# A change to a kernel

A Trainium2 kernel in Tile. Each change is traced through the code before it is run; then its result is given, and at the end why.

## The inputs

From the reference program:

~~~python
D_MODEL = 1024
BATCH = 1
SEQ = 256
DEPTH = 2
HEAD_DIM = 64
BLOCK = 128
A_Q_HEADS = 8
A_KV_HEADS = 2
A_WINDOW = 128
B_Q_HEADS = 8
B_KV_HEADS = 2
CMP_LEN = 32
CMP_STRIDE = 16
CMP_HIDDEN = 128
SLC_LEN = 64
N_SLC = 16
N_LOCAL_SLC = 2
B_WINDOW = 512
D_FF = 2816
CONV_WIDTH = 3
ROPE_THETA = 10000.0
EPS = 1e-6
TINY = 1e-30
A_WIDTH = A_Q_HEADS * HEAD_DIM
A_KV_WIDTH = A_KV_HEADS * HEAD_DIM
B_WIDTH = B_Q_HEADS * HEAD_DIM
B_KV_WIDTH = B_KV_HEADS * HEAD_DIM
N_NSA_GATES = 3 * B_Q_HEADS
IN_SIZES = (A_WIDTH, A_KV_WIDTH, A_KV_WIDTH,
            B_WIDTH, B_KV_WIDTH, B_KV_WIDTH, B_KV_WIDTH, B_KV_WIDTH, B_KV_WIDTH, B_KV_WIDTH,
            N_NSA_GATES, D_MODEL, D_MODEL)
IN_COLS = sum(IN_SIZES)
kernel_name = 'hybrid_swa_sink_nsa_convffn'
_drawn_inputs = setup_inputs
def setup_inputs(seed: int = 0) -> dict:
    key = jax.random.key(seed)
    ks = jax.random.split(key, 20)
    f32 = jnp.float32
    def nrm(k, shape, scale):
        return scale * jax.random.normal(k, shape, f32)
    x = nrm(ks[0], (BATCH, SEQ, D_MODEL), 1.0)
    positions = jnp.broadcast_to(jnp.arange(SEQ, dtype=jnp.int32)[None, :], (BATCH, SEQ))
    return {
        'x': x,
        'positions': positions,
        'attn_pre_gain': 1.0 + nrm(ks[1], (DEPTH, D_MODEL), 0.05),
        'attn_post_gain': 1.0 + nrm(ks[2], (DEPTH, D_MODEL), 0.05),
        'ffn_pre_gain': 1.0 + nrm(ks[3], (DEPTH, D_MODEL), 0.05),
        'ffn_post_gain': 1.0 + nrm(ks[4], (DEPTH, D_MODEL), 0.05),
        'w_in': nrm(ks[5], (DEPTH, D_MODEL, IN_COLS), D_MODEL ** -0.5),
        'attn_sinks': nrm(ks[6], (DEPTH, A_Q_HEADS), 1.0),
        'cmp_pos_emb': nrm(ks[7], (DEPTH, 2, CMP_LEN, HEAD_DIM), 0.1),
        'cmp_w1': nrm(ks[8], (DEPTH, 2, CMP_LEN * HEAD_DIM, CMP_HIDDEN), (CMP_LEN * HEAD_DIM) ** -0.5),
        'cmp_b1': nrm(ks[9], (DEPTH, 2, CMP_HIDDEN), 0.01),
        'cmp_w2': nrm(ks[10], (DEPTH, 2, CMP_HIDDEN, HEAD_DIM), CMP_HIDDEN ** -0.5),
        'w_branch_a': nrm(ks[11], (DEPTH, A_WIDTH, D_MODEL), A_WIDTH ** -0.5),
        'w_branch_b': nrm(ks[12], (DEPTH, B_WIDTH, D_MODEL), B_WIDTH ** -0.5),
        'w_out': nrm(ks[13], (DEPTH, D_MODEL, D_MODEL), D_MODEL ** -0.5),
        'ffn_w_up': nrm(ks[14], (DEPTH, D_MODEL, 2 * D_FF), D_MODEL ** -0.5),
        'ffn_conv_w': nrm(ks[15], (DEPTH, CONV_WIDTH, 2 * D_FF), CONV_WIDTH ** -0.5),
        'ffn_conv_b': nrm(ks[16], (DEPTH, 2 * D_FF), 0.01),
        'ffn_w_down': nrm(ks[17], (DEPTH, D_FF, D_MODEL), D_FF ** -0.5),
    }
def setup_inputs(seed=0):
    import zlib
    import numpy as np
    out = dict(_drawn_inputs(seed))
    spreads = {}
    factors = {'cmp_b1': 5.087, 'ffn_conv_b': 4.811}
    for name, (base, spread) in spreads.items():
        noise = np.random.default_rng([zlib.crc32(name.encode()), seed]).standard_normal(out[name].shape)
        drawn = base * np.exp(spread * noise) if base else spread * noise
        out[name] = __import__('jax').numpy.asarray(drawn.astype(out[name].dtype))
    for name, factor in factors.items():
        out[name] = (out[name] * factor).astype(out[name].dtype)
    return out
~~~

## The kernel

This version passes the check below. Parts that the changes do not touch are left out, as marked.

~~~python
import heapq
import math
from contextlib import ExitStack
import concourse.bass as bass
import concourse.tile as tile
from concourse import mybir
from concourse._compat import with_exitstack
F32 = mybir.dt.float32
F32R = mybir.dt.float32r
I32 = mybir.dt.int32
AF = mybir.ActivationFunctionType
ALU = mybir.AluOpType
AX = mybir.AxisListType
P = 128
T = 256
D = 1024
KD = D // P
DEPTH = 2
DFF = 2816
NJ = DFF // P
EPS = 1e-6
TINY = 1e-30
BIG = 3.0e38
GUARD = 1.0e30
MAGIC = 12582912.0
QKV = 2048
SCALE = 64 ** -0.5
C_ID = 0
C_CAUSAL = 128
C_BAND = 384
C_CMP = 640
C_BD = 672
C_FREQ = 680
C_W = 712
R_GAIN, R_B1, R_POS = 0, 32, 36
R_CW, R_CB = 128, 392
R_N = 480
def r32(ap):
    return ap.bitcast(F32)
MANUAL = None
@with_exitstack
def tile_hybrid_trunk(
    ctx: ExitStack,
    tc: tile.TileContext,
    x, positions, attn_pre_gain, attn_post_gain, ffn_pre_gain, ffn_post_gain,
    w_in, attn_sinks, cmp_pos_emb, cmp_w1, cmp_b1, cmp_w2,
    w_branch_a, w_branch_b, w_out, ffn_w_up, ffn_conv_w, ffn_conv_b, ffn_w_down,
    consts, out,
):
    nc = tc.nc
    act, dve, pool, pe = nc.scalar, nc.vector, nc.gpsimd, nc.tensor
    cp = ctx.enter_context(tc.tile_pool(name="cp", bufs=1))
    wp = ctx.enter_context(tc.tile_pool(name="wp", bufs=4))
    ap_ = ctx.enter_context(tc.tile_pool(name="ap", bufs=1))
    sp = ctx.enter_context(tc.tile_pool(name="sp", bufs=4))
    ps = ctx.enter_context(tc.tile_pool(name="ps", bufs=2, space=bass.MemoryType.PSUM))
    if MANUAL:
        ctx.enter_context(tc.manual_schedule(engines=MANUAL))
    uid = [0]
    def nm(s):
        uid[0] += 1
        return f"{s}_{uid[0]}"
    def bank(tag):
        return ps.tile([P, 512], F32, tag=tag, name=nm(tag))
    def k4(dt=F32):
        return sp.tile([P, D], dt, tag="k4", bufs=3, name=nm("k4"))
    def k2(dt=F32):
        return sp.tile([P, 512], dt, tag="k2", bufs=9, name=nm("k2"))
    def k1(dt=F32):
        return sp.tile([P, T], dt, tag="k1", bufs=11, name=nm("k1"))
    def small(tag, w, bufs=4, dt=F32):
        return sp.tile([P, w], dt, tag=tag, bufs=bufs, name=nm(tag))
    def big8(tag, bufs):
        return ap_.tile([P, KD, T], F32R, tag=tag, bufs=bufs, name=nm(tag))
    def copy(dst, src, scale=1.0):
        act.activation(dst, src, AF.Copy, scale=scale)
    def sub(dst, a, b, eng=None):
        (eng or dve).tensor_tensor(dst, a, b, ALU.subtract)
    clock = [0]
    due = []
    def at(tick, fn):
        heapq.heappush(due, (tick, uid[0], fn))
        uid[0] += 1
    def later(n, fn):
        at(clock[0] + n, fn)
    def run_due():
        while due and due[0][0] <= clock[0]:
            heapq.heappop(due)[2]()
    def part(fn):
        fn()
        clock[0] += 1
        run_due()
    def idle(n):
        for _ in range(n):
            clock[0] += 1
            run_due()
    class Stream:
        def __init__(self):
            self.specs, self.made, self.used = [], [], 0
        def add(self, src, a, b, tag="w", eng=None, ahead=2):
            self.specs.append((src, a, b, tag, eng, ahead))
        def make(self):
# ... lines 103 to 108 left out
            st = wp.tile([P, a, b], F32, tag="st", bufs=4, name=nm("st"))
# ... lines 110 to 115 left out
            if tag == "w":
                hi = wp.tile([P, a, b], F32R, tag="wh", name=nm("wh"))
                lo = wp.tile([P, a, b], F32R, tag="wl", name=nm("wl"))
            elif tag in ("q8", "kB"):
                both = ap_.tile([P, 2, a, b], F32R, tag=tag, bufs=TAGS[tag], name=nm(tag))
                hi, lo = both[:, 0], both[:, 1]
            elif tag == "joint":
                both = wp.tile([P, a, 2, b], F32R, tag="wh", name=nm("wj"))
                hi, lo = both[:, :, 0], both[:, :, 1]
            else:
                hi = ap_.tile([P, a, b], F32R, tag=tag, bufs=TAGS[tag], name=nm(tag))
                lo = ap_.tile([P, a, b], F32R, tag=tag, bufs=TAGS[tag], name=nm(tag))
            copy(hi, st)
            sub(lo, st, r32(hi), eng)
            self.made.append((hi, lo, both))
        def next(self, a, b):
            while len(self.made) < len(self.specs) and len(self.made) <= self.used + self.specs[len(self.made)][5]:
                self.make()
            assert self.specs[self.used][1:3] == (a, b), (self.used, self.specs[self.used][1:3], (a, b))
            self.used += 1
            return self.made[self.used - 1]
    TAGS = {"kB": 1, "sg": 2, "q8": 3}
    W = Stream()
    IN_TILES = [(0, 512), (512, 512), (1536, 512), (2048, 280), (1024, 512), (2328, 384), (2712, 384), (3096, 512), (3608, 512)]
    def stream_layer(l):
        wi = w_in[l].rearrange("(k p) n -> p k n", p=P)
        n = 0
        for i, (c0, w) in enumerate(IN_TILES):
            for c in range(4):
                W.add(wi[:, 2 * c:2 * c + 2, c0:c0 + w], 2, w, eng=pool if (n % 4 == 3 and i > 1) else None,
                      ahead=0 if i == 1 and c < 2 else 2)
                n += 1
            if i == 5:
                for kd in range(2):
                    w1 = cmp_w1[l, kd].rearrange("(pr p) h -> p pr h", p=P)
                    for h in range(4):
                        W.add(w1[:, 4 * h:4 * h + 4, :], 4, P, "joint")
        for wb in (w_branch_a, w_branch_b):
            v = wb[l].rearrange("(k p) n -> p k n", p=P)
# ... lines 155 to 158 left out
        for k in range(8):
            W.add(wo[:, k:k + 1, :], 1, D, {2: "kB", 5: "sg"}.get(k, "w"), ahead=1 if k > 5 else 2)
        wu = ffn_w_up[l].rearrange("(k p) n -> p k n", p=P)
        wd = ffn_w_down[l].rearrange("(j p) n -> p j n", p=P)
        w0 = wu.rearrange("p k (h n) -> p k h n", h=2)[:, :, :, 0:256]
        for c in range(4):
            W.add(w0[:, 2 * c:2 * c + 2], 2, (2, 256), "q8" if c == 0 else "w", ahead=0)
        for j in range(2, NJ + LAG):
            if j < NJ:
                W.add(wu[:, :, j * P:(j + 1) * P], 8, P, ahead=0 if j < 3 else 2)
                W.add(wu[:, :, DFF + j * P:DFF + (j + 1) * P], 8, P, ahead=0 if j < 3 else 2)
            if j >= LAG:
                jj = j - LAG
                W.add(wd[:, jj:jj + 1, :], 1, D, "sg" if jj == NJ - 1 else "kB" if jj == NJ - 2 else "w")
    LAG = 2
    for l in range(DEPTH):
        stream_layer(l)
    X = cp.tile([P, 2, D], F32, name="X")
    xv = x[0].rearrange("(t p) d -> p t d", p=P)
    def gain_tile(which, l):
        g = ap_.tile([P, D], F32, tag="gain", bufs=2, name=nm("gain"))
        nc.sync.dma_start(g, which[l].partition_broadcast(P))
        return g
    cst = cp.tile([P, C_W], F32, name="cst")
# ... lines 183 to 186 left out
    def row_load(start, src):
        n = src.shape[0]
        i = 0
        while i < n:
            r = start + i
            c = min(n - i, P - r % P)
            act.dma_start(rows[r % P:r % P + c, r // P, :], src[i:i + c])
            i += c
    row_load(R_GAIN, attn_pre_gain.rearrange("l (k p) -> (l k) p", p=P))
    act.dma_start(cst[:, P:], consts[:, P:])
    pos_i = cp.tile([P, 2], I32, name="pos_i")
    act.dma_start(pos_i, positions[0].rearrange("(t p) -> p t", p=P), allow_slow_non_contiguous=True)
    sink = cp.tile([P, DEPTH, 8], F32, name="sink")
# ... lines 200 to 203 left out
    ident_r = cp.tile([P, P], F32R, name="ident_r")
# ... lines 205 to 210 left out
    nsink = cp.tile([P, DEPTH, 8], F32, name="nsink")
    neg_half = cp.tile([P, 1], F32, name="neg_half")
    pool.memset(neg_half, -0.5)
    vec = cp.tile([P, R_N], F32, name="vec")
    nc.sync.dma_start(X[:, 1, :], xv[:, 1, :])
    def load_vec(i0, i1):
        b = bank("T")
        w = min(R_N, i1 * P) - i0 * P
        for i in range(i0, i1):
            n = min(P, R_N - i * P)
            pe.transpose(b[:, (i - i0) * P:(i - i0) * P + n], rows[:n, i, :], ident[:n, :n])
        dve.tensor_copy(vec[:, i0 * P:i0 * P + w], b[:, :w])
    def cw(l, c, jj):
        o = R_CW + (l * 3 + c) * 44 + jj
        return vec[:, o:o + 1]
    def cb(l, jj):
        o = R_CB + l * 44 + jj
        return vec[:, o:o + 1]
    VT = [cp.tile([P, 17 * 64], F32R, name=f"VT{i}") for i in range(3)]
    for v in VT:
        pool.memset(r32(v), 0.0)
    tab = cp.tile([P, 4, 2, 64], F32, name="tab")
# ... lines 233 to 256 left out
    def rstd_of(s2):
        r = small("rstd", 1, 8)
        dve.tensor_scalar(r, s2[:, 0:1], s2[:, 1:2], EPS, ALU.add, ALU.add)
        pool.tensor_tensor(r, r, neg_half, ALU.pow)
        return r
    def mean_sq(halves):
        s2 = small("s2", 2, 6)
        j = k4()
        for n, h in enumerate(halves):
            act.activation(j[:, n * 512:(n + 1) * 512], h, AF.Square, scale=1.0 / 32.0, accum_out=s2[:, n:n + 1])
        return s2
    def halves(ap):
        return [ap[:, 0:512], ap[:, 512:1024]]
    def mm3(o, xh, xl, wh, wl, first, last):
        pe.matmul(o, xh, wh, start=first, stop=False, skip_group_check=True)
        pe.matmul(o, xh, wl, start=False, stop=False, skip_group_check=True)
        pe.matmul(o, xl, wh, start=False, stop=last, skip_group_check=True)
    def t4(src, dst_hi, dst_lo):
        b = bank("T")
        for k in range(4):
            pe.transpose(b[:, k * P:(k + 1) * P], src[:, k * P:(k + 1) * P], ident)
        bv = b.rearrange("p (k c) -> p k c", k=4)
        copy(dst_hi, bv)
        sub(dst_lo, bv, r32(dst_hi))
    def t8(src, pair, t):
        tk = slice(t * P, (t + 1) * P)
        for h in range(2):
            t4(src[:, h * 512:(h + 1) * 512], pair[0][:, h * 4:h * 4 + 4, tk], pair[1][:, h * 4:h * 4 + 4, tk])
    def post_norm(t, banks, gain):
        s2 = mean_sq(banks)
        g = [k2(), k2()]
        for n in range(2):
            dve.tensor_tensor(g[n], banks[n], gain[:, n * 512:(n + 1) * 512], ALU.mult)
        r = rstd_of(s2)
        for n in range(2):
            xs = X[:, t, n * 512:(n + 1) * 512]
            dve.scalar_tensor_tensor(xs, g[n], r, xs, ALU.mult, ALU.add)
    def pre_attn(t, pair, gain, rs, delay):
        xg = k4()
        for n in range(2):
            c = slice(n * 512, (n + 1) * 512)
            dve.tensor_tensor(xg[:, c], X[:, t, c], gain[:, c], ALU.mult)
        rs[t] = rstd_of(mean_sq(halves(X[:, t, :])))
        later(delay, lambda: t8(xg, pair, t))
    def pre_attn_first(t, pair, rs):
        tk = slice(t * P, (t + 1) * P)
        for h in range(2):
# ... lines 304 to 312 left out
        rs[t] = rstd_of(mean_sq(halves(X[:, t, :])))
    def attn_layer(l, xp, rs, gains, first):
        xh, xl = xp
        base = clock[0]
        SG = [ap_.tile([P, QKV], F32, tag="sg", bufs=2, name=nm("SG")) for _ in range(2)]
        done = set()
        def in_tile(i, tag, fin, tmajor=False):
# ... lines 320 to 322 left out
            def go(t, c):
                if c not in chs:
                    chs[c] = W.next(2, w)
                ch = chs[c]
                tk = slice(t * P, (t + 1) * P)
                for k in range(2):
                    kk = 2 * c + k
                    mm3(bk[t][:, :w], xh[:, kk, tk], xl[:, kk, tk], ch[0][:, k, :], ch[1][:, k, :], kk == 0, kk == 7)
                if c == 3:
                    fin(t, bk[t])
                if tmajor and t == 1 and c < 2:
                    W.make()
            order = [(t, c) for t in range(2) for c in range(4)] if tmajor else [(t, c) for c in range(4) for t in range(2)]
            for t, c in order:
                part(lambda: go(t, c))
        rq = [None, None]
        last_exp = [None]
        def heads(b, c0, n):
            return b[:, c0:c0 + n * 64].rearrange("p (h d) -> p h d", h=n)
        def rope(src, t, q, h):
            cs, sn = (tab[:, 0, t], tab[:, 1, t]) if q else (tab[:, 2, t], tab[:, 3, t])
            d = k2()[:, 0:h * 64].rearrange("p (h d) -> p h d", h=h)
            e = k2()[:, 0:h * 64].rearrange("p (h d) -> p h d", h=h)
            dve.scalar_tensor_tensor(d, src, rs[t], cs[:, None, :].to_broadcast([P, h, 64]), ALU.mult, ALU.mult)
            for a, b in ((0, 32), (32, 0)):
                dve.scalar_tensor_tensor(e[:, :, a:a + 32], src[:, :, b:b + 32], rs[t],
                                         sn[:, None, a:a + 32].to_broadcast([P, h, 32]), ALU.mult, ALU.mult)
            pool.tensor_tensor(d, d, e, ALU.add)
            return d
        def stack_T(stk, dst, key, n):
            def fn():
                b = bank("T")
                for h in range(4):
                    pe.transpose(b[:, h * P:(h + 1) * P].bitcast(F32R), stk[:, h * P:(h + 1) * P], ident_r)
                copy(dst, b.rearrange("p (h c) -> p h c", h=4) if n == 0 else b.rearrange("p (g s c) -> p g s c", g=2, s=2))
                done.add(key)
            return fn
        def q_rot(qT, t, h0, src, key, delay):
            d = rope(src, t, True, 4)
            stk = k2(F32R)
            sv = stk.rearrange("p (h a d) -> p h a d", h=4, a=2)
            copy(sv[:, :, 0, :], d)
            sub(sv[:, :, 1, :], d, r32(sv[:, :, 0, :]), pool)
            later(delay, stack_T(stk, qT[:, h0:h0 + 4, t * P:(t + 1) * P], key, 0))
        def q_raw(qT, t, h0, src, key, delay):
            if rq[t] is None:
                rq[t] = small("rq", 1)
                pool.tensor_scalar(rq[t], rs[t], -SCALE, None, ALU.mult)
            stk = k2(F32R)
            sv = stk.rearrange("p (h a d) -> p h a d", h=4, a=2)
            copy(sv[:, :, 0, :], src, scale=rq[t])
            dve.scalar_tensor_tensor(sv[:, :, 1, :], src, rq[t], r32(sv[:, :, 0, :]), ALU.mult, ALU.subtract)
            later(delay, stack_T(stk, qT[:, h0:h0 + 4, t * P:(t + 1) * P], key, 0))
        def k_rot(kT, t, src, key, delay):
            rk = rope(src, t, False, 2)
            stk = k2(F32R)
            sv = stk.rearrange("p (g s a d) -> p g s a d", g=2, s=2, a=2)
            kb = rk[:, :, None, :].to_broadcast([P, 2, 2, 64])
            copy(sv[:, :, 0], kb)
            sub(sv[:, :, 1], kb, r32(sv[:, :, 0]))
            later(delay, stack_T(stk, kT[:, :, :, t * P:(t + 1) * P], key, 1))
        def v_split(V, t, src, key):
            vb = V.rearrange("p (b d) -> p b d", d=64)
            vh, vl = vb[:, t * 8 + 1:t * 8 + 6:4, :], vb[:, t * 8 + 3:t * 8 + 8:4, :]
            copy(vh, src, scale=rs[t])
            dve.scalar_tensor_tensor(vl, src, rs[t], r32(vh), ALU.mult, ALU.subtract)
            done.add(key)
        qA, qB, qR = big8("q8", 3), big8("q8", 3), big8("q8", 3)
        kA = ap_.tile([P, 2, 2, T], F32R, tag="kA", name=nm("kA"))
        kB = ap_.tile([P, 2, 2, 2, T], F32R, tag="kB", name=nm("kB"))
        kS, kW = kB[:, 0], kB[:, 1]
        vA, vS, vW = VT
        OB = [[None, None], [None, None]]
        OT = [None, None]
        GE = [None, None]
        NS = [small("ns", 24, 2) for _ in range(2)]
        kvd = [[None, None], [None, None]]
        cc = {}
        def fin_a(t, b):
            q_rot(qA, t, 0, heads(b, 0, 4), ("qA", t, 0), 3)
            q_rot(qA, t, 4, heads(b, 256, 4), ("qA", t, 1), 4)
        def fin_b(t, b):
            k_rot(kA, t, heads(b, 0, 2), ("kA", t), 2)
            v_split(vA, t, heads(b, 128, 2), ("vA", t))
            q_rot(qB, t, 0, heads(b, 256, 4), ("qB", t, 0), 4)
            q_raw(qR, t, 0, heads(b, 256, 4), ("qR", t, 0), 5)
        def fin_c(t, b):
            q_rot(qB, t, 4, heads(b, 0, 4), ("qB", t, 1), 3)
            q_raw(qR, t, 4, heads(b, 0, 4), ("qR", t, 1), 4)
            for kd in range(2):
                kvd[t][kd] = k2()
                dv = kvd[t][kd][:, 0:256].rearrange("p (g a d) -> p g a d", g=2, a=2)
                src = heads(b, 256 + kd * 128, 2)
                copy(dv, src[:, :, None, :].to_broadcast([P, 2, 2, 64]), scale=rs[t])
            if t == 1:
                later(2, lambda: cmp_blocks(0))
                later(3, lambda: cmp_blocks(1))
        def fin_d(t, b):
            k_rot(kS, t, heads(b, 0, 2), ("kS", t), 2)
            v_split(vS, t, heads(b, 128, 2), ("vS", t))
            k_rot(kW, t, heads(b, 256, 2), ("kW", t), 3)
            v_split(vW, t, heads(b, 384, 2), ("vW", t))
        def fin_gate(i):
            c0, w = IN_TILES[i]
            def fin(t, b):
                if i == 3:
                    copy(NS[t], b[:, 0:24], scale=rs[t])
                    copy(SG[t][:, 0:256], b[:, 24:280], scale=rs[t])
                    ge = sp.tile([P, 8, 3], F32, tag="ge", bufs=2, name=nm("ge"))
                    act.activation(ge, NS[t].rearrange("p (h b) -> p h b", b=3), AF.Exp, scale=-1.0)
                    dve.tensor_scalar(ge, ge, 1.0, None, ALU.add)
                    GE[t] = ge
                else:
                    o = c0 - 2072
                    copy(SG[t][:, o:o + w], b[:, :w], scale=rs[t])
            return fin
        class Unit:
            def __init__(self, t, g, br, qT, qn, sets, mask):
                self.t, self.g, self.br, self.qT, self.qn, self.sets, self.mask = t, g, br, qT, qn, sets, mask
                self.ns, self.nk = len(sets), (t + 1) * P
            def scores(self):
                t, g, ns, nk = self.t, self.g, self.ns, self.nk
                assert (self.qn, t, g) in done
                assert all((n, i) in done for _, _, n, _ in self.sets for i in range(t + 1))
# ... lines 447 to 474 left out
            def probs_T(self):
# ... lines 476 to 491 left out
                for s in range(ns):
                    for kb in range(t + 1):
# ... lines 494 to 497 left out
                        copy(ph, b)
                        sub(pl, b, r32(ph))
                        self.ph.append((s, kb, ph, pl))
            def values(self):
# ... lines 502 to 506 left out
                for s, kb, ph, pl in self.ph:
                    V = self.sets[s][1]
                    for par in range(2):
                        c = slice(par * 256, par * 256 + 256)
                        v = []
                        for part_ in range(2):
                            blk = 1 + 2 * ((kb * 2 + g) * 2 + part_) - par
                            v.append(V[:, blk * 64:blk * 64 + P])
                        mm3_(ov, v, ph[:, c], pl[:, c], first)
                        first = False
                done.add(("O", self.br, t, g, self.sets[0][3]))
            def plan(self, tick):
                at(tick, self.scores)
                a = tick + self.d[0]
                at(a, self.probs_T)
                at(a + self.d[1], self.values)
                return a + self.d[1]
            d = (3, 2)
        def mm3_(o, w, ph, pl, first):
            pe.matmul(o, w[0], ph, start=first, stop=False, skip_group_check=True)
            pe.matmul(o, w[1], ph, start=False, stop=False, skip_group_check=True)
            pe.matmul(o, w[0], pl, start=False, stop=True, skip_group_check=True)
        def out_T(br, g):
            if OT[br] is None:
                OT[br] = big8("q8", 3)
            bv = OB[br][g].rearrange("p (k c) -> p k c", k=2)
            ho = OT[br][:, g * 2:g * 2 + 2, :]
            copy(ho, bv)
            sub(OT[br][:, 4 + g * 2:6 + g * 2, :], bv, r32(ho))
        def cmp_blocks(kd):
            M = ap_.tile([P, 8, 18, 5], F32R, tag="M", bufs=2, name=nm("M"))
            cc["M", kd] = M
            pool.memset(r32(M), 0.0)
            b = bank("T")
            for g in range(2):
                for t in range(2):
                    pe.transpose(b[:, (g * 2 + t) * P:(g * 2 + t + 1) * P], kvd[t][kd][:, g * P:(g + 1) * P], ident)
            bv = b.rearrange("p (g c pr two) -> p two pr g c", g=2, c=16, two=2)
            for par in range(2):
                rr = slice(par * 64, par * 64 + 64)
                for g in range(2):
                    ho = M[rr, :, 0:16, g]
                    copy(ho, bv[rr, par, :, g, :])
                    sub(M[rr, :, 0:16, 3 + g], bv[rr, par, :, g, :], r32(ho))
            o = R_POS + (l * 2 + kd) * 16
            pv = vec[:, o:o + 16].rearrange("p (h q) -> p q h", h=2)
            copy(M[:, :, 0:2, 2], pv)
            sub(M[:, :, 2:4, 2], pv, r32(M[:, :, 0:2, 2]))
        def cmp_w2_load(kd):
            w2 = small("w2", 64, 2)
            nc.sync.dma_start(w2, cmp_w2[l, kd])
            w2d = k1(F32R).rearrange("p (s a d) -> p s a d", s=2, a=2)
            w2b = w2[:, None, :].to_broadcast([P, 2, 64])
            copy(w2d[:, 0], w2b)
            sub(w2d[:, 1], w2b, r32(w2d[:, 0]))
            cc["w2", kd] = w2d
        def cmp_hidden(kd):
            M = cc["M", kd]
            hb = bank("S")
            for c in range(4):
                both = W.next(4, P)[2]
                for i in range(4):
                    pr = 4 * c + i
                    o = pr // 8
                    pe.matmul(hb[0:80, 0:256], M[:, pr % 8].rearrange("p c k -> p (c k)")[:, o * 5:o * 5 + 80], both[:, i].rearrange("p s h -> p (s h)"),
                              start=(pr == 0), stop=(pr == 15), skip_group_check=True)
            hv = k1()
            copy(hv[0:80, :], hb[0:80, 0:256])
            cc["hv", kd] = hv
            later(1, lambda: cmp_hidden_T(kd))
        def cmp_hidden_T(kd):
            hv = cc["hv", kd]
            tb = bank("T")
            for i in range(2):
                pe.transpose(tb[:, i * 80:(i + 1) * 80], hv[0:80, i * P:(i + 1) * P], ident[0:80, 0:80])
            hs = small("hs", 160, 2)
            dve.tensor_copy(hs, tb[:, 0:160])
            bs = small("bs", 1, 2)
            b1 = vec[:, R_B1 + l * 2 + kd:R_B1 + l * 2 + kd + 1]
            pool.tensor_tensor(bs, hs[:, 2:3], hs[:, 12:13], ALU.add)
            pool.tensor_tensor(bs, bs, hs[:, 82:83], ALU.add)
            pool.tensor_tensor(bs, bs, b1, ALU.add)
            z, z3 = small("z", 32, 2), small("z3", 32, 2)
            hg = hs.rearrange("p (s c k) -> p s k c", s=2, k=5)
            zg = z.rearrange("p (g c) -> p g c", g=2)
            pool.tensor_scalar(zg, hg[:, 0, 3:5, :], bs, None, ALU.add)
            pool.tensor_tensor(zg, zg, hg[:, 0, 0:2, :], ALU.add)
            pool.tensor_tensor(zg, zg, hg[:, 1, 0:2, :], ALU.add)
            pool.tensor_tensor(z3, z, z, ALU.mult)
            pool.tensor_scalar(z3, z3, 0.044715, 1.0, ALU.mult, ALU.add)
            pool.tensor_tensor(z3, z3, z, ALU.mult)
            cc["z", kd] = (z, z3)
            later(3, lambda: cmp_gelu(kd))
        def cmp_gelu(kd):
            z, z3 = cc["z", kd]
            act.activation(z3, z3, AF.Tanh, scale=math.sqrt(2.0 / math.pi))
            dve.scalar_tensor_tensor(z3, z3, 1.0, z, ALU.add, ALU.mult)
            w2d = cc["w2", kd]
            if kd == 0:
                hh = k1(F32R)[:, 0:64].rearrange("p (s c) -> p s c", s=2)
                copy(hh[:, 0], z3, scale=0.5)
                dve.scalar_tensor_tensor(hh[:, 1], z3, 0.5, r32(hh[:, 0]), ALU.mult, ALU.subtract)
            else:
                zv = z3.rearrange("p (g c) -> p g c", g=2)
                hh = k1(F32R).rearrange("p (s g r c) -> p s g r c", s=2, g=2, r=4)
                for g in range(2):
                    zb = zv[:, g, None, :].to_broadcast([P, 4, 16])
                    copy(hh[:, 0, g], zb, scale=0.5)
                    dve.scalar_tensor_tensor(hh[:, 1, g], zb, 0.5, r32(hh[:, 0, g]), ALU.mult, ALU.subtract)
            def proj():
                o = bank("S")
                if kd == 0:
                    pe.matmul(o[:, 0:64], w2d[:, 0].rearrange("p a d -> p (a d)"), hh.rearrange("p a c -> p (a c)"), start=True, stop=False, skip_group_check=True)
                    pe.matmul(o[:, 0:32], w2d[:, 1].rearrange("p a d -> p (a d)"), hh[:, 0], start=False, stop=True, skip_group_check=True)
                    kc = small("kc", 64, 1)
                    dve.tensor_copy(kc, o[:, 0:64])
                    dve.tensor_tensor(kc[:, 0:32], kc[:, 0:32], kc[:, 32:64], ALU.add)
                    kcs = ap_.tile([P, 2, 2, 16], F32R, tag="kcs", name=nm("kcs"))
                    kcv = kc[:, 0:32].rearrange("p (g c) -> p g c", g=2)
                    copy(kcs[:, :, 0, :], kcv)
                    sub(kcs[:, :, 1, :], kcv, r32(kcs[:, :, 0, :]))
                    cc["k"] = kcs
                    return
                lh = hh[:, 0].rearrange("p g r c -> p (g r c)")
                ll = hh[:, 1].rearrange("p g r c -> p (g r c)")
                mm3(o[:, 0:64], lh, ll, w2d[:, 0, 0, :], w2d[:, 1, 0, :], True, True)
                vr = small("vr", 64, 1)
                vq = small("vq", 64, 1, F32R)
                copy(vq, o[:, 0:64])
                sub(vr, o[:, 0:64], r32(vq))
                vbd = ap_.tile([P, 2, 8, 64], F32R, tag="vbd", name=nm("vbd"))
                bdb = m_bd[:, :, None].to_broadcast([P, 8, 64])
                pool.tensor_tensor(vbd[:, 0], r32(vq)[:, None, :].to_broadcast([P, 8, 64]), bdb, ALU.mult)
                pool.tensor_tensor(vbd[:, 1], vr[:, None, :].to_broadcast([P, 8, 64]), bdb, ALU.mult)
                cc["v"] = vbd
            later(2, proj)
        def cmp_scores(t):
            kcs = cc["k"]
            assert all(("qR", t, i) in done for i in range(2))
            b = bank("S")
            for h in range(8):
                pe.matmul(b[:, h * 32:h * 32 + 32], qR[:, h, t * P:(t + 1) * P], kcs[:, h // 4].rearrange("p s c -> p (s c)"),
                          start=(h == 0), stop=True, skip_group_check=True)
            sm = k1()[:, 0:P].rearrange("p (h c) -> p h c", h=8)
            cc["sm", t] = sm
            mk = m_cmp[:, t * 16:t * 16 + 16]
            bv = b[:, 0:256].rearrange("p (h s c) -> p h s c", h=8, s=2)
            dve.tensor_tensor(sm, bv[:, :, 0, :], mk[:, None, :].to_broadcast([P, 8, 16]), ALU.add)
            dve.tensor_tensor(sm, sm, bv[:, :, 1, :], ALU.add)
            mn, dn = small("cmn", 8, 2), small("cdn", 8, 2)
            dve.tensor_reduce(mn, sm, AX.X, ALU.min)
            dve.tensor_scalar(mn, mn, GUARD, None, ALU.min)
            dve.tensor_tensor(sm, mn[:, :, None].to_broadcast([P, 8, 16]), sm, ALU.subtract)
            last_exp[0] = act.activation(sm, sm, AF.Exp)
            dve.tensor_reduce(dn, sm, AX.X, ALU.add)
            dve.tensor_scalar(dn, dn, TINY, None, ALU.max)
            dve.tensor_tensor(dn, dn, GE[t][:, :, 0], ALU.mult)
            dve.reciprocal(dn, dn)
            dve.tensor_tensor(sm, sm, dn[:, :, None].to_broadcast([P, 8, 16]), ALU.mult)
        def cmp_probs_T():
            b = bank("T")
            for t in range(2):
                pe.transpose(b[:, t * P:(t + 1) * P], cc["sm", t].rearrange("p h c -> p (h c)"), ident)
            ph, pl = k1(F32R), k1(F32R)
            copy(ph, b[:, 0:256])
            sub(pl, b[:, 0:256], r32(ph))
            cc["p"] = ph, pl
        def cmp_values():
            ph, pl = cc["p"]
            vbd = cc["v"]
            for k in range(4):
                o = OB[1][k // 2][:, (k % 2) * 256:(k % 2) * 256 + 256]
                w = [vbd[:, s, 2 * k:2 * k + 2, :].rearrange("p h d -> p (h d)") for s in range(2)]
                mm3_(o, w, ph, pl, False)
        B = lambda k: base + k
        sA, sS, sW = (kA, vA, "kA", 0), (kS, vS, "kS", 1), (kW, vW, "kW", 2)
        for (t, g), tick in zip(((0, 0), (0, 1), (1, 0), (1, 1)), PLAN["A"]):
            e = Unit(t, g, 0, qA, "qA", [sA], m_band).plan(B(tick))
            if t == 1:
                at(max(e, B(PLAN["A"][3])) + 1, lambda g=g: out_T(0, g))
        for g in range(2):
            Unit(0, g, 1, qB, "qB", [sS, sW], m_causal).plan(B(PLAN["B0"][g]))
        for i, (s_, g) in enumerate(((sS, 0), (sS, 1), (sW, 0), (sW, 1))):
            e = Unit(1, g, 1, qB, "qB", [s_], m_causal).plan(B(PLAN["B1"][i]))
        c = B(PLAN["C"])
        at(c, lambda: cmp_scores(0))
        at(c + 1, lambda: cmp_scores(1))
        at(c + 4, cmp_probs_T)
        at(c + 6, cmp_values)
        for g in range(2):
            at(max(c + 6, e) + 1, lambda g=g: out_T(1, g))
        def sigmoids(n):
            with tc.issue_after(last_exp[0].ins):
                for t in range(2):
                    s = SG[t][:, n * D:(n + 1) * D]
                    act.activation(s, s, AF.Sigmoid)
        at(B(max(PLAN["C"] + 1, PLAN["B1"][3])) + 1, lambda: sigmoids(0))
        at(B(74), lambda: sigmoids(1))
        in_tile(0, "mm", fin_a, tmajor=True)
        if first:
# ... lines 707 to 713 left out
        in_tile(5, "mm", fin_gate(5))
        for kd in range(2):
            part(lambda: cmp_hidden(kd))
        for i in range(6, 9):
            in_tile(i, "mm", fin_gate(i))
        gains["attn_post"] = gain_tile(attn_post_gain, l)
        yp = big8("x8", 2), big8("x8", 2)
        def branch(br):
            for n in range(2):
                ch = {}
                for t in range(2):
                    b = bank("mm" if n == 0 else "S")
                    def go(c):
                        if c not in ch:
                            ch[c] = W.next(2, 512)
                        for k in range(2):
                            kk = 2 * c + k
                            tk = slice(t * P, (t + 1) * P)
                            mm3(b, OT[br][:, kk, tk], OT[br][:, 4 + kk, tk], ch[c][0][:, k, :], ch[c][1][:, k, :], kk == 0, kk == 3)
                        if c == 1:
                            s = SG[t][:, br * D + n * 512:br * D + (n + 1) * 512]
                            dve.tensor_tensor(s, b, s, ALU.mult)
                            if br == 1:
                                ya = SG[t][:, n * 512:(n + 1) * 512]
                                dve.tensor_tensor(ya, ya, s, ALU.add)
                                tk = slice(t * P, (t + 1) * P)
                                later(1, lambda: t4(ya, yp[0][:, n * 4:n * 4 + 4, tk], yp[1][:, n * 4:n * 4 + 4, tk]))
                    for c in range(2):
                        part(lambda: go(c))
        branch(0)
        branch(1)
        return yp
    def out_layer(l, yp, gains):
        gains["ffn_pre"] = gain_tile(ffn_pre_gain, l)
        res = [[bank("O"), bank("O")], [bank("S"), bank("S")]]
        hp = big8("q8", 3), big8("q8", 3)
        ch = {}
        def go(t, k):
            if k not in ch:
                ch[k] = W.next(1, D)
            w = ch[k]
            tk = slice(t * P, (t + 1) * P)
            for n in range(2):
                nn = slice(n * 512, (n + 1) * 512)
                mm3(res[t][n], yp[0][:, k, tk], yp[1][:, k, tk], w[0][:, 0, nn], w[1][:, 0, nn], k == 0, k == 7)
            if k == 7:
                after(t)
        def after(t):
            gf = gains["ffn_pre"]
            post_norm(t, res[t], gains["attn_post"])
            xg = k4()
            s2 = mean_sq(halves(X[:, t, :]))
            for n in range(2):
                c = slice(n * 512, (n + 1) * 512)
                dve.tensor_tensor(xg[:, c], X[:, t, c], gf[:, c], ALU.mult)
            r = rstd_of(s2)
            for n in range(2):
                c = slice(n * 512, (n + 1) * 512)
                dve.tensor_scalar(xg[:, c], xg[:, c], r, None, ALU.mult)
            later(5 if t == 0 else 4, lambda: t8(xg, hp, t))
        order = [(0, k) for k in range(6)] + [(1, 0), (1, 1), (0, 6), (1, 2), (0, 7), (1, 3), (1, 4), (1, 5), (1, 6), (1, 7)]
        for t, k in order:
            part(lambda: go(t, k))
            if (t, k) in ((0, 7), (1, 4), (1, 5), (1, 7)):
                W.make()
        return hp
    def ffn_layer(l, hp, gains, last):
        hh, hl = hp
        gains["ffn_post"] = gain_tile(ffn_post_gain, l)
        if not last:
            gains["attn_pre"] = gain_tile(attn_pre_gain, l + 1)
        banks = {}
        def down_bank(t):
            if t not in banks:
                banks[t] = [bank("S" if t == 0 else "O") for _ in range(2)]
            return banks[t]
        def conv(b, jj, half):
            c = k1()
            u = b[:, half * T:(half + 1) * T]
            act.activation(c, u, AF.Identity, bias=cb(l, jj), scale=cw(l, 2, jj))
            dve.scalar_tensor_tensor(c[:, 1:T], u[:, 0:T - 1], cw(l, 1, jj), c[:, 1:T], ALU.mult, ALU.add)
            dve.scalar_tensor_tensor(c[:, 2:T], u[:, 0:T - 2], cw(l, 0, jj), c[:, 2:T], ALU.mult, ALU.add)
            return c
        up_bank, up_w, gs, wdn = {}, {}, {}, {}
        def up(j, half, c0, c1):
            if j not in up_bank:
                up_bank[j] = bank("T" if j % 4 < 2 else "mm")
            if (j, half) not in up_w:
                up_w[j, half] = W.next(8, P)
            wh, wl, _ = up_w[j, half]
            o = up_bank[j][:, half * T + c0:half * T + c1]
            for k in range(8):
                pe.matmul(o, wh[:, k, :], hh[:, k, c0:c1], start=(k == 0), stop=False, skip_group_check=True)
                pe.matmul(o, wh[:, k, :], hl[:, k, c0:c1], start=False, stop=False, skip_group_check=True)
                pe.matmul(o, wl[:, k, :], hh[:, k, c0:c1], start=False, stop=(k == 7), skip_group_check=True)
        def act_gate(j):
            b = up_bank.pop(j)
            ca = conv(b, j, 0)
            cv = conv(b, 22 + j, 1)
            act.activation(ca, ca, AF.Gelu_apprx_tanh)
            dve.tensor_tensor(ca, ca, cv, ALU.mult)
            gh, gl = k1(F32R), k1(F32R)
            copy(gh, ca)
            sub(gl, ca, r32(gh))
            gs[j] = (gh, gl)
        def down(j, t):
            if j not in wdn:
                wdn[j] = W.next(1, D)
            wh, wl, _ = wdn[j]
            gh, gl = gs[j]
            bk = down_bank(t)
            tk = slice(t * P, (t + 1) * P)
            for n in range(2):
                nn = slice(n * 512, (n + 1) * 512)
                mm3(bk[n], gh[:, tk], gl[:, tk], wh[:, 0, nn], wl[:, 0, nn], j == 0, j == NJ - 1)
        ub = {t: bank("mm") for t in range(2)}
        uw = {}
        def up_first(t, c):
            if c not in uw:
                uw[c] = W.next(2, (2, 256))
            tk = slice(t * P, (t + 1) * P)
            for k in range(2):
                kk = 2 * c + k
                mm3(ub[t], hh[:, kk, tk], hl[:, kk, tk], uw[c][0][:, k, :], uw[c][1][:, k, :], kk == 0, kk == 7)
            if t == 1:
                W.make()
            if c == 3:
                us = k2()
                copy(us, ub[t])
                later(1 + t, lambda: up_first_T(t, us))
        def up_first_T(t, us):
            for j in range(2):
                if j not in up_bank:
                    up_bank[j] = bank("T")
                for half in range(2):
                    pe.transpose(up_bank[j][:, half * T + t * P:half * T + (t + 1) * P],
                                 us[:, half * 256 + j * P:half * 256 + (j + 1) * P], ident)
            if t == 1:
                act_gate(0)
                act_gate(1)
        for t in range(2):
            for c in range(4):
                part(lambda: up_first(t, c))
        for j in range(2, NJ):
            for half in range(2):
                part(lambda: up(j, half, 0, T))
            act_gate(j)
            for t in range(2):
                part(lambda: down(j - LAG, t))
        DEF = 2
        tail = [(j, t) for j in range(NJ - LAG, NJ) for t in range(2)]
        tail = [(NJ - 2, 0), (NJ - 1, 0), (NJ - 2, 1), (NJ - 1, 1)]
        rs = [None, None]
        xp = None if last else (big8("x8", 2), big8("x8", 2))
        def after(t):
            post_norm(t, banks[t], gains["ffn_post"])
            if last:
                nc.sync.dma_start(out[0].rearrange("(t p) d -> p t d", p=P)[:, t, :], X[:, t, :])
            else:
                pre_attn(t, xp, gains["attn_pre"], rs, 2 if t == 0 else 4)
        for j, t in tail:
            part(lambda: down(j, t))
            if j == NJ - 1:
                after(t)
        return xp, rs
    PLAN = {"A": (18, 22, 26, 31), "B0": (39, 44), "B1": (49, 53, 57, 61), "C": 66}
    rs = [None, None]
    xp = big8("x8", 2), big8("x8", 2)
    load_vec(0, 1)
    for t in range(2):
        pre_attn_first(t, xp, rs)
    def rope_later():
        pass
    def more_rows():
        row_load(R_CW, ffn_conv_w.rearrange("l c (j p) -> (l c j) p", p=P))
        row_load(R_CB, ffn_conv_b.rearrange("l (j p) -> (l j) p", p=P))
    pool.tensor_scalar(nsink, sink, -1.0, None, ALU.mult)
    rope_tables()
    more_rows()
    later(20, lambda: load_vec(1, 4))
    gains = {}
    for l in range(DEPTH):
        yp = attn_layer(l, xp, rs, gains, l == 0)
        hp = out_layer(l, yp, gains)
        xp, rs = ffn_layer(l, hp, gains, l == DEPTH - 1)
    idle(50)
_INS = ['x', 'positions', 'attn_pre_gain', 'attn_post_gain', 'ffn_pre_gain', 'ffn_post_gain',
        'w_in', 'attn_sinks', 'cmp_pos_emb', 'cmp_w1', 'cmp_b1', 'cmp_w2',
        'w_branch_a', 'w_branch_b', 'w_out', 'ffn_w_up', 'ffn_conv_w', 'ffn_conv_b', 'ffn_w_down']
_OUTS = [((1, 256, 1024), 'float32')]
# ... lines 904 to 920 left out
def kernel(**inputs):
# ... lines 922 to 928 left out
    for name in _INS + ["consts"]:
        a = _np.ascontiguousarray(_constants() if name == "consts" else inputs[name])
        arrays[f"in_{name}_dram"] = a
        args.append(nc.dram_tensor(f"in_{name}_dram", a.shape, _mybir.dt.from_np(a.dtype), kind="ExternalInput").ap())
    for i, (shape, dtype) in enumerate(_OUTS):
        dt = _mybir.dt.from_np(_np.dtype(dtype))
        args.append(nc.dram_tensor(f"out_{i}_dram", shape, dt, kind="ExternalOutput").ap())
# ... lines 936 to 941 left out
~~~

## The check

Each version is built for the chip and then run in the instruction-level simulator with its race detector on. The run must end, and the outputs must be finite and agree with the reference within bounds. A version can fail by a data race, a semaphore race, a deadlock, NaN or inf, wrong values, a read of memory that it has not written, or a refusal by the build. The simulator fills memory that was never written with NaN and refuses most reads of bytes that still belong to an earlier tile. Tile gives a tile its slot at its first write; tiles of one tag take their slots in the order in which the code first writes them, while other ready work may be reordered; a deadlock over slots is found when the kernel is built.

## Change 1, to the kernel above

~~~diff
--- before.py
+++ after.py
@@ -37,7 +37,10 @@
 R_N = 480
 def r32(ap):
     return ap.bitcast(F32)
-MANUAL = None
+MANUAL = {mybir.EngineType.PE}
+PLAN = {"A": (18, 22, 26, 31), "B0": (39, 44), "B1": (49, 53, 57, 61), "C": 66}
+DL = dict(qa0=4, qa1=5, ka=3, qb0=5, qr0=6, qb1=4, qr1=5, cb0=3, cb1=4, ks=3, kw=4, pT=(3, 4, 4), pv=2, hT=2, ge=4, pj=3,
+          cT=4, cv=6, yT=2, h0=5, h1=4, uf=2, x0=2, x1=4)
 @with_exitstack
 def tile_hybrid_trunk(
     ctx: ExitStack,
@@ -347,7 +350,7 @@
             for a, b in ((0, 32), (32, 0)):
                 dve.scalar_tensor_tensor(e[:, :, a:a + 32], src[:, :, b:b + 32], rs[t],
                                          sn[:, None, a:a + 32].to_broadcast([P, h, 32]), ALU.mult, ALU.mult)
-            pool.tensor_tensor(d, d, e, ALU.add)
+            dve.tensor_tensor(d, d, e, ALU.add)
             return d
         def stack_T(stk, dst, key, n):
             def fn():
@@ -362,7 +365,7 @@
             stk = k2(F32R)
             sv = stk.rearrange("p (h a d) -> p h a d", h=4, a=2)
             copy(sv[:, :, 0, :], d)
-            sub(sv[:, :, 1, :], d, r32(sv[:, :, 0, :]), pool)
+            sub(sv[:, :, 1, :], d, r32(sv[:, :, 0, :]))
             later(delay, stack_T(stk, qT[:, h0:h0 + 4, t * P:(t + 1) * P], key, 0))
         def q_raw(qT, t, h0, src, key, delay):
             if rq[t] is None:
@@ -399,28 +402,28 @@
         kvd = [[None, None], [None, None]]
         cc = {}
         def fin_a(t, b):
-            q_rot(qA, t, 0, heads(b, 0, 4), ("qA", t, 0), 3)
-            q_rot(qA, t, 4, heads(b, 256, 4), ("qA", t, 1), 4)
+            q_rot(qA, t, 0, heads(b, 0, 4), ("qA", t, 0), DL["qa0"])
+            q_rot(qA, t, 4, heads(b, 256, 4), ("qA", t, 1), DL["qa1"])
         def fin_b(t, b):
-            k_rot(kA, t, heads(b, 0, 2), ("kA", t), 2)
+            k_rot(kA, t, heads(b, 0, 2), ("kA", t), DL["ka"])
             v_split(vA, t, heads(b, 128, 2), ("vA", t))
-            q_rot(qB, t, 0, heads(b, 256, 4), ("qB", t, 0), 4)
-            q_raw(qR, t, 0, heads(b, 256, 4), ("qR", t, 0), 5)
+            q_rot(qB, t, 0, heads(b, 256, 4), ("qB", t, 0), DL["qb0"])
+            q_raw(qR, t, 0, heads(b, 256, 4), ("qR", t, 0), DL["qr0"])
         def fin_c(t, b):
-            q_rot(qB, t, 4, heads(b, 0, 4), ("qB", t, 1), 3)
-            q_raw(qR, t, 4, heads(b, 0, 4), ("qR", t, 1), 4)
+            q_rot(qB, t, 4, heads(b, 0, 4), ("qB", t, 1), DL["qb1"])
+            q_raw(qR, t, 4, heads(b, 0, 4), ("qR", t, 1), DL["qr1"])
             for kd in range(2):
                 kvd[t][kd] = k2()
                 dv = kvd[t][kd][:, 0:256].rearrange("p (g a d) -> p g a d", g=2, a=2)
                 src = heads(b, 256 + kd * 128, 2)
                 copy(dv, src[:, :, None, :].to_broadcast([P, 2, 2, 64]), scale=rs[t])
             if t == 1:
-                later(2, lambda: cmp_blocks(0))
-                later(3, lambda: cmp_blocks(1))
+                later(DL["cb0"], lambda: cmp_blocks(0))
+                later(DL["cb1"], lambda: cmp_blocks(1))
         def fin_d(t, b):
-            k_rot(kS, t, heads(b, 0, 2), ("kS", t), 2)
+            k_rot(kS, t, heads(b, 0, 2), ("kS", t), DL["ks"])
             v_split(vS, t, heads(b, 128, 2), ("vS", t))
-            k_rot(kW, t, heads(b, 256, 2), ("kW", t), 3)
+            k_rot(kW, t, heads(b, 256, 2), ("kW", t), DL["kw"])
             v_split(vW, t, heads(b, 384, 2), ("vW", t))
         def fin_gate(i):
             c0, w = IN_TILES[i]
@@ -517,11 +520,10 @@
                 done.add(("O", self.br, t, g, self.sets[0][3]))
             def plan(self, tick):
                 at(tick, self.scores)
-                a = tick + self.d[0]
+                a = tick + DL["pT"][self.ns * self.t + self.ns - 1 if self.t else self.ns - 1]
                 at(a, self.probs_T)
-                at(a + self.d[1], self.values)
-                return a + self.d[1]
-            d = (3, 2)
+                at(a + DL["pv"], self.values)
+                return a + DL["pv"]
         def mm3_(o, w, ph, pl, first):
             pe.matmul(o, w[0], ph, start=first, stop=False, skip_group_check=True)
             pe.matmul(o, w[1], ph, start=False, stop=False, skip_group_check=True)
@@ -573,7 +575,7 @@
             hv = k1()
             copy(hv[0:80, :], hb[0:80, 0:256])
             cc["hv", kd] = hv
-            later(1, lambda: cmp_hidden_T(kd))
+            later(DL["hT"], lambda: cmp_hidden_T(kd))
         def cmp_hidden_T(kd):
             hv = cc["hv", kd]
             tb = bank("T")
@@ -596,7 +598,7 @@
             pool.tensor_scalar(z3, z3, 0.044715, 1.0, ALU.mult, ALU.add)
             pool.tensor_tensor(z3, z3, z, ALU.mult)
             cc["z", kd] = (z, z3)
-            later(3, lambda: cmp_gelu(kd))
+            later(DL["ge"], lambda: cmp_gelu(kd))
         def cmp_gelu(kd):
             z, z3 = cc["z", kd]
             act.activation(z3, z3, AF.Tanh, scale=math.sqrt(2.0 / math.pi))
@@ -639,7 +641,7 @@
                 pool.tensor_tensor(vbd[:, 0], r32(vq)[:, None, :].to_broadcast([P, 8, 64]), bdb, ALU.mult)
                 pool.tensor_tensor(vbd[:, 1], vr[:, None, :].to_broadcast([P, 8, 64]), bdb, ALU.mult)
                 cc["v"] = vbd
-            later(2, proj)
+            later(DL["pj"], proj)
         def cmp_scores(t):
             kcs = cc["k"]
             assert all(("qR", t, i) in done for i in range(2))
@@ -691,10 +693,10 @@
         c = B(PLAN["C"])
         at(c, lambda: cmp_scores(0))
         at(c + 1, lambda: cmp_scores(1))
-        at(c + 4, cmp_probs_T)
-        at(c + 6, cmp_values)
+        at(c + DL["cT"], cmp_probs_T)
+        at(c + DL["cv"], cmp_values)
         for g in range(2):
-            at(max(c + 6, e) + 1, lambda g=g: out_T(1, g))
+            at(max(c + DL["cv"], e) + 1, lambda g=g: out_T(1, g))
         def sigmoids(n):
             with tc.issue_after(last_exp[0].ins):
                 for t in range(2):
@@ -737,7 +739,7 @@
                                 ya = SG[t][:, n * 512:(n + 1) * 512]
                                 dve.tensor_tensor(ya, ya, s, ALU.add)
                                 tk = slice(t * P, (t + 1) * P)
-                                later(1, lambda: t4(ya, yp[0][:, n * 4:n * 4 + 4, tk], yp[1][:, n * 4:n * 4 + 4, tk]))
+                                later(DL["yT"], lambda: t4(ya, yp[0][:, n * 4:n * 4 + 4, tk], yp[1][:, n * 4:n * 4 + 4, tk]))
                     for c in range(2):
                         part(lambda: go(c))
         branch(0)
@@ -770,7 +772,7 @@
             for n in range(2):
                 c = slice(n * 512, (n + 1) * 512)
                 dve.tensor_scalar(xg[:, c], xg[:, c], r, None, ALU.mult)
-            later(5 if t == 0 else 4, lambda: t8(xg, hp, t))
+            later(DL["h0"] if t == 0 else DL["h1"], lambda: t8(xg, hp, t))
         order = [(0, k) for k in range(6)] + [(1, 0), (1, 1), (0, 6), (1, 2), (0, 7), (1, 3), (1, 4), (1, 5), (1, 6), (1, 7)]
         for t, k in order:
             part(lambda: go(t, k))
@@ -840,7 +842,7 @@
             if c == 3:
                 us = k2()
                 copy(us, ub[t])
-                later(1 + t, lambda: up_first_T(t, us))
+                later(DL["uf"] + t, lambda: up_first_T(t, us))
         def up_first_T(t, us):
             for j in range(2):
                 if j not in up_bank:
@@ -870,13 +872,12 @@
             if last:
                 nc.sync.dma_start(out[0].rearrange("(t p) d -> p t d", p=P)[:, t, :], X[:, t, :])
             else:
-                pre_attn(t, xp, gains["attn_pre"], rs, 2 if t == 0 else 4)
+                pre_attn(t, xp, gains["attn_pre"], rs, DL["x0"] if t == 0 else DL["x1"])
         for j, t in tail:
             part(lambda: down(j, t))
             if j == NJ - 1:
                 after(t)
         return xp, rs
-    PLAN = {"A": (18, 22, 26, 31), "B0": (39, 44), "B1": (49, 53, 57, 61), "C": 66}
     rs = [None, None]
     xp = big8("x8", 2), big8("x8", 2)
     load_vec(0, 1)
~~~

### Trace

**Step 1. The hunks in order.**
- `MANUAL` becomes `{PE}`, which turns on `tc.manual_schedule`. `PLAN` moves to module level with the same values, and the table `DL` is new.
- `rope`: the add `d, d, e` moves from GpSimd to VectorE (two `k2` tiles).
- `q_rot`: the low-part `sub` moves from GpSimd to VectorE (`stk`, `k2`).
- `fin_a` to `fin_d`: every `stack_T` and `cmp_blocks` delay rises by 1 (bank `T`, `k2` lifetimes, the `done` asserts).
- `Unit.plan`: the `probs_T` delay is 3 or 4 by index, and `pv` stays 2.
- `hT` 1→2, `ge` 3→4, `pj` 2→3 (`hv`, `z`, `hh`).
- `cT`=4 and `cv`=6 are unchanged.
- `yT` 1→2 (the deferred `t4` into `yp`, tag `x8`).
- `h0`, `h1`, `x0`, `x1` are unchanged. `uf` turns 1+t into 2+t (`us`, `up_bank`).
- The local `PLAN` is removed.

**Step 2. The clock.** `part` runs `fn()`, then `clock[0] += 1`, then `run_due()`. A `later(n)` made in the part at clock c fires at the end of the part at clock c+n−1. With n=1 that is the end of the same part. With n=2 it is the end of the next part, so the Python loop variables may have advanced by then.

**Step 3. Engine moves.** Are the operands legal on VectorE? `d`, `e` and `stk` are full 128-partition SBUF tiles, so both inputs start in quadrant 0. The Trainium skill ("VectorE: DVE Perf Modes") ties its hang to two SBUF inputs that start in different quadrants, which is not the case here. `d` and `e` are written by the three preceding VectorE instructions, and Tile tracks those read-after-write pairs through the tiles. Closed.

**Step 4. The `done` asserts.** Lines 707 to 713 are left out, so the ticks assume eight parts per tile in `IN_TILES` order.
- Tile 0 finishes at 3 and 7, so `qA` is done at 7, 8, 11, 12.
- Tile 1 finishes at 14 and 15, so `kA` is done at 17 and 18. The first `scores` at 18 needs only `("kA", 0)`, and t=1 starts at 26.
- Tile 2 finishes at 22 and 23, so `kS` and `kW` are done by 27, before 39.
- Tile 4 finishes at 38 and 39, so `("qB", 0, 1)` is done at 42 against `B0[1]`=44. `qR` is done by 44 against 66.

Each assert holds with at least one tick of room.

**Step 5. `plan`.** The index is 0 for (t=0, ns=1), 1 for (t=1, ns=1) and 1 for (t=0, ns=2), all inside `(3, 4, 4)`.
- The A units run `values` at 23, 27, 32, 37.
- `out_T(0,0)` fires at max(32,31)+1=33, after the last `qA` scores at 31 frees a `q8` slot. `out_T(0,1)` fires at 38.
- The B units run `values` at 45, 50, 55, 59, 63, 67, and `cmp_values` runs at 72.
- `out_T(1,g)` fires at max(72,67)+1=73, as before.

Writers precede readers throughout.

**Step 6. Compression chain.** `cmp_blocks` fires at 42 and 43, and `cmp_hidden` runs at 48 and 49, so `cc["M", kd]` exists. After that come `cmp_hidden_T` at 50/51, `cmp_gelu` at 54/55 and `proj` at 57/58. `cc["k"]` is needed at 66 and `cc["v"]` at 72. In these lambdas `kd` is a function parameter, so the longer delay cannot rebind it.

**Step 7. Slots under the manual PE schedule.** Does `k2` (9 slots) run out at `fin_c`? The t=0 call leaves two `stk` and two `kvd`. The t=1 call peaks at 4+`d`+`e`+`stk`=7 and ends at 8. `d` and `e` are released without any PE work. The use of `k2` in `scores` and `probs_T` is left out and is not counted. No cycle follows from the printed lines, although the margin is one slot.

**Step 8. `yT`=2.** The line is `later(DL["yT"], lambda: t4(ya, yp[0][:, n * 4:n * 4 + 4, tk], yp[1][:, n * 4:n * 4 + 4, tk]))`. `ya` and `tk` are locals of that call of `go`. `n` is the loop variable of `branch` and is read only when the lambda fires. Does it still hold the same value? Take the eight parts of `branch(1)` at clocks X to X+7:

| Scheduled in part (n,t,c) | clock | fires at end of part | n then | writes |
|---|---|---|---|---|
| (0,0,1) | X+1 | X+2 = (0,1,0) | 0 | `yp[:, 0:4, 0:128]` |
| (0,1,1) | X+3 | X+4 = (1,0,0) | **1** | `yp[:, 4:8, 128:256]` |
| (1,0,1) | X+5 | X+6 = (1,1,0) | 1 | `yp[:, 4:8, 0:128]` |
| (1,1,1) | X+7 | X+8, first `out_layer` part | 1 | `yp[:, 4:8, 128:256]` |

With the old delay of 1, the second row fired inside part X+3, where n was still 0. Now `ya = SG[1][:, 0:512]` is transposed into chunks 4 to 7. The fourth row then overwrites those chunks with the right data. No line writes `yp[0][:, 0:4, 128:256]` or `yp[1][:, 0:4, 128:256]`.

**Step 9. Who reads those bytes.** `out_layer.go` issues `mm3(res[t][n], yp[0][:, k, tk], yp[1][:, k, tk], ...)`.
- Parts (0,0) to (0,5) read tokens 0:128, which rows one and three wrote.
- The seventh part, (1,0), reads `yp[0][:, 0, 128:256]`, and (1,1), (1,2), (1,3) read chunks 1 to 3.

`yp = big8("x8", 2), big8("x8", 2)` shares its two slots with `xp`, which `pre_attn_first` filled for both token tiles. Those bytes therefore still belong to `xp`. The simulator refuses such a read, and it occurs in layer 0 on every schedule, because the gap is fixed at trace time. Shapes stay `[P, 4, 128]`, so the build has no mismatch to catch.

**Step 10. `uf`.** Let the eight `up_first` parts sit at U to U+7. `up_first_T(1, us)` is due at U+7+3=U+10 and fires at the end of part U+9, `up(2, 1, ...)`. That comes before `act_gate(2)` and before `down(0, 0)` at U+10, so `gs[0]` exists just in time. `t` and `us` belong to `up_first`'s own call. `up_bank[2]` takes `mm` (2%4=2), and `copy(us, ub[0])` frees its slot without needing a later PE instruction. `up_bank[0]` and `up_bank[1]` hold both `T` banks, and `up` next asks for `T` at j=4, after `act_gate(0)`. Closed.

**Step 11. Removed lines.** `PLAN` inside `attn_layer` now resolves to the module-level dict with identical values. `d = (3, 2)` had its printed uses only in `plan`, and all were rewritten. No wait goes with either removal.

**Step 12. Weighing.** The fault in steps 8 and 9 is certain: half of `yp` for token tile 1 is never written, and the matmul at `go(1, 0)` in layer 0 reads bytes of the earlier `xp` tiles. A slot deadlock from the manual PE schedule and the longer `k2` lifetimes would surface earlier, at build. It is only possible, and the printed counts do not produce it. Wrong values would follow only if the read were allowed. The forecast is a refused read of another tile's data at the first `mm3` for t=1 in `out_layer`.

Verdict before the run: it reads memory that it has not written, or goes out of bounds (chance of passing: 2 in 100).

### Result

The version read memory that it had not written, or went out of bounds.

~~~text
RuntimeError: Attempt to read data for sbuf tensor x8_523_2086 (id: 380) accessed memory that's potentially conflicting with
  - x8_2_100 (line 77, id: 19)
~~~

## Trying a fix

Step 8 found this fault, and step 9 its reader: `x8_523_2086` is a layer 0 `yp` tile and `x8_2_100` an `xp` tile from before it in the same slot. The late lambda must keep the `n` of its own part; binding it as a default keeps `DL["yT"]` at 2.

~~~diff
--- before.py
+++ after.py
@@ -740,5 +740,5 @@
                                 dve.tensor_tensor(ya, ya, s, ALU.add)
                                 tk = slice(t * P, (t + 1) * P)
-                                later(DL["yT"], lambda: t4(ya, yp[0][:, n * 4:n * 4 + 4, tk], yp[1][:, n * 4:n * 4 + 4, tk]))
+                                later(DL["yT"], lambda n=n: t4(ya, yp[0][:, n * 4:n * 4 + 4, tk], yp[1][:, n * 4:n * 4 + 4, tk]))
                     for c in range(2):
                         part(lambda: go(c))
~~~

With `n` bound, the row due at X+4 writes chunks 0 to 3 of tokens 128:256, three parts before `go(1, 0)` reads them, and the last row fires after `go(0, 0)`, which reads chunk 0 only; `go(1, 4)` comes later. No tile is added. The build already passed, so a slot deadlock is unlikely, though this moves no PE instruction. What remains is a later fault in the FFN or in layer 1 that the refused read hid. Chance of passing: 88 in 100.

The patched version passed the check.

The patched version passed, so with `n` bound `yT=2`, the other raised delays and the manual PE schedule hold together; it was not run on a chip. The patch cures the fault, and gives up nothing of the change. No other printed lambda needs it. "three parts before `go(1, 0)`" is false: the row fires in part X+4 and `(1, 0)` is part X+14, ten later.

## Why change 1 failed

The rule comes from the code. A Python lambda reads a variable of an enclosing loop when it fires, not when `later` queues it.

The same late-bound `n` stood in the kernel before the change. A delay of 1 protected it: the call fired at the end of its own part, with `n` unchanged.

A chip would be harmed: stale `xp` values would enter the `w_out` projection for tokens 128:256.

The trace in hindsight. Step 8 decided it; its table and step 9's "seventh part" recount correctly.

Step 7 has one false count: "peaks at 4+`d`+`e`+`stk`=7". By its own tally the peak is 8: four `stk` and four `kvd`.

Steps 4 and 6 rested on an assumed tile order in left-out lines, step 7 on the unseen `scores` and `probs_T`, and step 9 on the unseen body of `pre_attn_first`.

The failing run reached the simulator, so the `done` asserts held and the build found no slot deadlock. The patched version, with the manual PE schedule and the longer `k2` delays kept, ran to the end with values in bounds, which bears out the verdicts of steps 7 and 10.

To carry over. When the delay of a callback deferred through `later` grows, list each variable its lambda takes from an enclosing loop and find the value it holds in the part where the callback now fires. Then confirm that every slice of the destination tile still has a writer before its first read.
